# A change to a kernel

A Trainium2 kernel in raw Bass. Each change is traced through the code before it is run; then its result is given, and at the end why.

## The inputs

From the reference program:

~~~python
D_MODEL = 1024
BATCH = 1
SEQ = 256
DEPTH = 2
GMLP_GROUPS = 8
GMLP_GROUP_DIM = 64
GMLP_WIDTH = GMLP_GROUPS * GMLP_GROUP_DIM
CHUNK = 128
MLA_HEADS = 8
QK_NOPE_DIM = 64
QK_ROPE_DIM = 32
V_HEAD_DIM = 64
Q_LORA_RANK = 384
KV_LORA_RANK = 256
QK_HEAD_DIM = QK_NOPE_DIM + QK_ROPE_DIM
MLA_WIDTH = MLA_HEADS * V_HEAD_DIM
ROPE_THETA = 10000.0
Q_BLOCK = 128
IN_SPLITS = (
    GMLP_WIDTH,
    2 * GMLP_WIDTH,
    2 * GMLP_WIDTH + Q_LORA_RANK,
    2 * GMLP_WIDTH + Q_LORA_RANK + KV_LORA_RANK,
    2 * GMLP_WIDTH + Q_LORA_RANK + KV_LORA_RANK + QK_ROPE_DIM,
    2 * GMLP_WIDTH + Q_LORA_RANK + KV_LORA_RANK + QK_ROPE_DIM + D_MODEL,
)
IN_TOTAL = 2 * GMLP_WIDTH + Q_LORA_RANK + KV_LORA_RANK + QK_ROPE_DIM + 2 * D_MODEL
DENSE_FF = 2752
N_EXPERTS = 8
TOP_K = 2
EXPERT_FF = 3584
MOE_BLOCK = 128
N_DENSE = (DEPTH + 1) // 2
N_MOE = DEPTH // 2
EPS = 1e-6
kernel_name = "hybrid_gmlp_mla_moe_block"
_drawn_inputs = setup_inputs
def setup_inputs(seed: int = 0) -> dict:
    key = jax.random.key(seed)
    ks = iter(jax.random.split(key, 32))
    L, D = DEPTH, D_MODEL
    def nrm(shape, scale):
        return jax.random.normal(next(ks), shape, jnp.float32) * scale
    return {
        "x": nrm((BATCH, SEQ, D), 1.0),
        "c": nrm((BATCH, D), 1.0),
        "positions": jnp.broadcast_to(jnp.arange(SEQ, dtype=jnp.int32)[None, :], (BATCH, SEQ)),
        "ada_w": nrm((L, D, 6 * D), D ** -0.5),
        "ada_b": nrm((L, 6 * D), 0.02),
        "norm_mix_pre": 1.0 + nrm((L, D), 0.05),
        "norm_mix_post": 1.0 + nrm((L, D), 0.05),
        "norm_ffn_pre": 1.0 + nrm((L, D), 0.05),
        "norm_ffn_post": 1.0 + nrm((L, D), 0.05),
        "w_in": nrm((L, D, IN_TOTAL), D ** -0.5),
        "gmlp_ln_g": 1.0 + nrm((L, GMLP_WIDTH), 0.05),
        "gmlp_ln_b": nrm((L, GMLP_WIDTH), 0.02),
        "gmlp_ws": nrm((L, GMLP_GROUPS, CHUNK, CHUNK), CHUNK ** -0.5),
        "gmlp_bs": 1.0 + nrm((L, GMLP_GROUPS, CHUNK), 0.02),
        "mla_q_norm": 1.0 + nrm((L, Q_LORA_RANK), 0.05),
        "mla_w_uq": nrm((L, Q_LORA_RANK, MLA_HEADS * QK_HEAD_DIM), Q_LORA_RANK ** -0.5),
        "mla_kv_norm": 1.0 + nrm((L, KV_LORA_RANK), 0.05),
        "mla_w_ukv": nrm((L, KV_LORA_RANK, MLA_HEADS * (QK_NOPE_DIM + V_HEAD_DIM)), KV_LORA_RANK ** -0.5),
        "w_branch_a": nrm((L, GMLP_WIDTH, D), GMLP_WIDTH ** -0.5),
        "w_branch_b": nrm((L, MLA_WIDTH, D), MLA_WIDTH ** -0.5),
        "w_out": nrm((L, D, D), D ** -0.5),
        "ffn_w_gate": nrm((N_DENSE, D, DENSE_FF), D ** -0.5),
        "ffn_w_up": nrm((N_DENSE, D, DENSE_FF), D ** -0.5),
        "ffn_w_down": nrm((N_DENSE, DENSE_FF, D), DENSE_FF ** -0.5),
        "moe_router": nrm((N_MOE, D, N_EXPERTS), D ** -0.5),
        "moe_router_bias": nrm((N_MOE, N_EXPERTS), 0.01),
        "moe_w1": nrm((N_MOE, N_EXPERTS, D, EXPERT_FF), D ** -0.5),
        "moe_w3": nrm((N_MOE, N_EXPERTS, D, EXPERT_FF), D ** -0.5),
        "moe_w2": nrm((N_MOE, N_EXPERTS, EXPERT_FF, D), EXPERT_FF ** -0.5),
    }
def setup_inputs(seed=0):
    import zlib
    import numpy as np
    out = dict(_drawn_inputs(seed))
    spreads = {}
    factors = {'mla_q_norm': 5.888, 'gmlp_ln_b': 2.67}
    for name, (base, spread) in spreads.items():
        noise = np.random.default_rng([zlib.crc32(name.encode()), seed]).standard_normal(out[name].shape)
        drawn = base * np.exp(spread * noise) if base else spread * noise
        out[name] = __import__('jax').numpy.asarray(drawn.astype(out[name].dtype))
    for name, factor in factors.items():
        out[name] = (out[name] * factor).astype(out[name].dtype)
    return out
~~~

## The kernel

This version passes the check below. Parts that the changes do not touch are left out, as marked.

~~~python
from contextlib import ExitStack
import numpy as np
import concourse.bass as bass
from concourse import mybir
P = 128
D = 1024
SEQ = 256
T = SEQ // P
K = D // P
L = 2
GROUPS, GDIM = 8, 64
GW = GROUPS * GDIM
# ... lines 13 to 22 left out
FF_TILES = [(g, c) for g, w in enumerate(FF_SIZES) for c in range((w + P - 1) // P)]
# ... lines 24 to 28 left out
EXPERTS = 8
# ... lines 30 to 35 left out
NRAW, NHIGH, NLOW = 5, 5, 4
EXTRA = 2
# ... lines 38 to 45 left out
i32 = mybir.dt.int32
ALU = mybir.AluOpType
ACT = mybir.ActivationFunctionType
AX = mybir.AxisListType.X
# ... lines 50 to 63 left out
UNIT_AT = {u: i for i, u in enumerate(UNIT_ORDER)}
# ... lines 65 to 80 left out
def ffn_chunks():
    out = []
    for j, w in enumerate(FF_SIZES):
        at = FF_SIZES[:j].count(w)
        for kind in ("fg", "fu"):
# ... lines 86 to 90 left out
CHUNK = {name: s for s, (name, _, _, _) in enumerate(WEIGHTS)}
# ... lines 92 to 99 left out
def stream():
    out = [("first", 0, k) for k in range(K)]
    for s in range(PLAIN, NW):
        for a, (_, _, at) in enumerate(ADA_AT):
# ... lines 104 to 108 left out
RAW_OF = {(kind, n, q): r for r, (kind, n, q) in enumerate(STREAM)}
NR = len(STREAM)
def raw_ring():
    out, free, fills, last = [], list(range(NRAW)), [0] * (NRAW + EXTRA), [None] * (NRAW + EXTRA)
    for r in range(NR + ITEMS * PER_ITEM):
        c = r - NR
        if c == JOIN:
            free = list(range(NRAW, NRAW + EXTRA)) + free
        slot = free.pop(0)
        if not (slot >= NRAW and c >= LEAVE):
# ... lines 119 to 126 left out
RING = raw_ring()
LAST_IN = [max(r for r, (s, _, _) in enumerate(RING) if s == slot) for slot in range(NRAW + EXTRA)]
GATES = [(l, v) for l, v in ADA if v in (G_M, G_F)]
def spot(kind, g, half=1):
# ... lines 131 to 141 left out
    return out
LAST = [(PER_ITEM - 2 + h, "w2", NG - 1, h) for h in range(2)]
# ... lines 144 to 149 stand in the diff
    out, at = [], [0, 0]
    for n in range(UNITS_ALL):
        small = n in SMALL_AT
        item, g = divmod(at[small], NG)
        out.append((LARGE + item if small else item, g))
# ... lines 155 to 159 left out
END = LARGE - 1
SMALL = [i >= LARGE for i, _ in UNITS]
# ... lines 162 to 164 left out
PREP_OF = {i: p for p, i in enumerate(PREPS)}
# ... lines 166 to 170 left out
GATHERED = {i: sum((o >= LARGE) == (i >= LARGE) for o in PREPS[1:p + 1]) for p, i in enumerate(PREPS)}
FINISHED = {i: f + 1 for f, i in enumerate(FINISH)}
# ... lines 173 to 179 stand in the diff
    kin = [o for o in order[:j] if (o >= LARGE) == (i >= LARGE)]
    return kin[-1] if kin else None
# ... lines 182 to 200 left out
def build(nc, A, out):
    with ExitStack() as ctx:
        def sb(name, shape, dt=f32):
            return ctx.enter_context(nc.sbuf_tensor(name, shape, dt))
        def sem(name):
            return ctx.enter_context(nc.semaphore(name))
        raw = sb("raw", [P, NRAW, CH])
        hi = sb("hi", [P, NHIGH, CH], f32r)
        lo = sb("lo", [P, NLOW, CH], f32r)
        x = sb("x_tok", [P, T, D])
        r2 = sb("r2", [P, T * D])
        r3 = sb("r3", [P, T * D])
        r4 = sb("r4", [P, 4 * 512])
        r5 = sb("r5", [P, T * HEADS * VD])
        r6 = sb("r6", [P, 2 * HEADS * SEQ])
        r7 = sb("r7", [P, D])
        gate_m = sb("gate_m", [P, D])
        cbc = sb("c_rows", [P, D])
        hTh, hTl = (sb(n, [P, K, SEQ], f32r) for n in ("hT_hi", "hT_lo"))
        bTh, bTl = (sb(n, [P, K, SEQ], f32r) for n in ("bT_hi", "bT_lo"))
# ... lines 221 to 225 left out
        before = sb("before", [P, P])
# ... lines 227 to 241 left out
        pos_tab, gate_tab = (sb(n, [P, T, ITEMS]) for n in ("pos_tab", "gate_tab"))
        pg = sb("pg", [P, T])
# ... lines 244 to 253 stand in the diff
        msy, msx = (sb(n, [P, T, 2]) for n in ("mean_sq_y", "mean_sq_x"))
        ps = ctx.enter_context(nc.psum_tensor("ps", [P, 8, 512], f32))
# ... lines 256 to 258 left out
        scratch = r3[:, 0:T * D].rearrange("p (t d) -> p t d", t=T)
        scratch_m = r5[:, :].rearrange("p (c s) -> p c s", c=2)
        hf = r3[:, 0:K * SEQ].rearrange("p (k s) -> p k s", k=K)
        h0 = r2[:, 0:K * SEQ].rearrange("p (k s) -> p k s", k=K)
# ... lines 263 to 269 left out
        qT = r6[0:QKD, 0:HEADS * SEQ].rearrange("p (h s) -> p h s", h=HEADS)
        kT = r6[0:QKD, HEADS * SEQ:2 * HEADS * SEQ].rearrange("p (h s) -> p h s", h=HEADS)
        ln_g, ln_b = r6[:, HEADS * SEQ:HEADS * SEQ + GW], r6[:, HEADS * SEQ + GW:HEADS * SEQ + 2 * GW]
        o_tok = r6[:, 0:T * GW].rearrange("p (t d) -> p t d", t=T)
# ... lines 274 to 280 stand in the diff
        c_row = r7[0:1, :]
        x_scaled = r7[:, :].rearrange("p (t d) -> p t d", t=T)
        early = [r4[:, 320:320 + 2 * (QR + KVR + ROPE)], r3[:, 0:2 * GW], r6[:, 0:1344], r3[:, 1024:1024 + 2 * GW],
                 r6[:, 1344:2688], r5[:, 0:2 * GW], r6[:, 2688:4032], gate_m[:, 0:2 * GW]]
        diag = r4[:, 4 * 512 - T * P:].rearrange("p (t s) -> p t s", t=T)
        slots_i, eidx_i = r4[:, 0:P].bitcast(i32), r4[:, P:P + EXPERTS].bitcast(i32)
        tok_i = r4[:, P + EXPERTS:P + EXPERTS + T].bitcast(i32)
# ... lines 288 to 293 left out
        stack = r2[:, 1280:1280 + HALF_CAP]
        slots_s = r2[:, 1344:1344 + P]
        x_rows_of = {False: cbc, True: gate_m}
        x_staged = {False: r3[:, 0:K * P].rearrange("p (k s) -> p k s", k=K),
                    True: r3[:, 1536:1536 + K * HALF_CAP].rearrange("p (k s) -> p k s", k=K)}
        y_rows = {False: r5[:, :], True: gate_m[:, :]}
        def x_pair(i):
            if i >= LARGE:
                both = (bTh, bTl)[(i - LARGE) % 2]
                return both[:, :, P:P + HALF_CAP], both[:, :, P + HALF_CAP:2 * P]
            at = slice((i % 2) * P, (i % 2 + 1) * P)
            return hTh[:, :, at], hTl[:, :, at]
        def x_both(i):
            return (bTh, bTl)[(i - LARGE) % 2][:, :, P:2 * P]
        h_both = bTh[:, 4:8, 0:P]
        def large_slots(n):
            return slice(4, 8) if n == UNITS_ALL - 1 else slice(0, 4)
        def raw_of(r, e=CH):
            slot = RING[r][0]
            return raw[:, slot, 0:e] if slot < NRAW else r6[:, (slot - NRAW) * CH:(slot - NRAW) * CH + e]
# ... lines 314 to 321 left out
        def hslots(g):
            return slice(4 * (g % 2), 4 * (g % 2) + 4)
# ... lines 324 to 328 left out
        def col(at, n=1):
# ... lines 330 to 333 left out
        raw_full = [sem(f"raw_full{i}") for i in range(NRAW + EXTRA)]
# ... lines 335 to 340 left out
        raw_done = sem("raw_done")
# ... lines 342 to 369 left out
        first_hot, idx_full, idx_ready = sem("first_hot"), sem("idx_full"), sem("idx_ready")
        xr_full, xr_act, xr_dve = sem("xr_full"), sem("xr_act"), sem("xr_dve")
        bw_ready, bw_full, ov_ready, hot0_ready, x0_act = (sem(n) for n in ("bw_ready", "bw_full", "ov_ready", "hot0_ready", "x0_act"))
# ... lines 373 to 379 stand in the diff
        v_step, v_loop, v_rows = sem("v_step"), sem("v_loop"), sem("v_rows")
        p_step = sem("p_step")
        block = ctx.enter_context(nc.Block())
        @block.sync
        def _(sp):
            sp.dma_start(c_row, A["c"]).then_inc(c_in, 16)
            for t in range(T):
                sp.dma_start(x[:, t, :], A["x"][0, t * P:(t + 1) * P, :]).then_inc(x_in[t], 16)
            def slot_free(r):
                slot, fill, before_ = RING[r]
# ... lines 390 to 396 stand in the diff
                _, t, (a, b), _ = WEIGHTS[s]
                sp.dma_start(early[s], A[t][a, b]).then_inc(early_in[s], 16)
            def first_pair(kk, arrived):
                for s in range(2):
                    _, t, (a, b), e = WEIGHTS[s]
                    at = slice(kk * e // 2, (kk + 1) * e // 2)
                    sp.dma_start(early[s][:, at], A[t][a, b][:, at]).then_inc(arrived[s], 16)
            for r, (kind, n, q) in enumerate(STREAM):
                slot_free(r)
                if kind == "first" and q < 2:
                    sp.dma_start(raw[:, q, 0:D], A["w_first"][q, :, 0:D]).then_inc(half_in[q], 16)
                    sp.dma_start(raw[:, q, D:CH], A["w_first"][q, :, D:CH]).then_inc(raw_full[q], 16)
                    if q == 0:
                        sp.dma_start(cols[:, :], A["cols"]).then_inc(consts_in, 16)
# ... lines 411 to 414 left out
                elif kind == "ada":
# ... lines 416 to 420 left out
                sp.dma_start(raw_of(r, e), src).then_inc(raw_full[RING[r][0]], 16)
                if kind == "first":
                    early_load(q)
            def moe_load(r, kind, e, g, half):
                slot_free(r)
                src = A["moe_" + kind]
                src = src[e, g, half] if isinstance(e, int) else \
                    src[bass.ds(e, 1), g, half, :, :].rearrange("e p n -> p (e n)")
                sp.dma_start(raw_of(r), src).then_inc(raw_full[RING[r][0]], 16)
# ... lines 430 to 438 left out
            for n, (i, g) in enumerate(UNITS):
                if g == 0 and i:
                    sp.wait_ge(experts_ready, 1)
                    expert[i] = sp.value_load(info[0:1, i:i + 1], min_val=0, max_val=EXPERTS - 1)
# ... lines 443 to 446 left out
            def store(n):
                for i, (t, half) in enumerate(((1, 0), (1, 1), (0, 0), (0, 1))):
                    sp.wait_ge(o_done, 4 * n + i + 1)
                    at = slice(half * 512, (half + 1) * 512)
                    sp.dma_start(out[0, t * P:(t + 1) * P, at], o_sb[:, t, at]).then_inc(out_done, 16)
                sp.wait_ge(out_done, 64 * (n + 1))
            sp.wait_ge(route_ready, 1)
            spare = sp.value_load(info[0:1, ITEMS:ITEMS + 1], min_val=0, max_val=SPARE)
            store(0)
            with sp.If(spare > 0):
                for i in range(EXPERTS, ITEMS):
                    with sp.If(spare > i - EXPERTS):
                        item_loads(i, sp.value_load(info[0:1, i:i + 1], min_val=0, max_val=EXPERTS - 1))
                store(1)
        @block.gpsimd
        def _(pool):
            def load_ws(l):
                pool.dma_start(r7[:, :], A["ws"][l]).then_inc(ws_in, 16)
            def load_ln(l):
                pool.dma_start(ln_g, A["ln_g"][l:l + 1].to_broadcast([P, GW])).then_inc(ln_in, 16)
                pool.dma_start(ln_b, A["ln_b"][l:l + 1].to_broadcast([P, GW])).then_inc(ln_in, 16)
            def spread_gate(g, dst, s):
# ... lines 469 to 471 left out
                pool.dma_start(dst[:, :], gate_rows[g:g + 1].rearrange("o p k -> o (p k)").to_broadcast([P, D])).then_inc(s, 16)
# ... lines 473 to 482 left out
            for j in range(SPARE):
                pool.memset(spare_no[:, j, :], float(j)).then_inc(p_step, 1)
            for f in range(HALF):
                value = float(np.float32(1.0) / np.float32(THETA) ** np.float32(2.0 * f / ROPE))
# ... lines 487 to 489 left out
            pool.iota(tok_i, pattern=[[P, T]], base=0, channel_multiplier=1).then_inc(p_step, 1)
            pool.memset(vals[:, :, :], 1.0).then_inc(p_step, 1)
# ... lines 492 to 510 left out
            C1 = 6.28125
            C2 = float(np.round((TWO_PI - C1) * 2 ** 20) / 2 ** 20)
            C3 = float(TWO_PI - C1 - C2)
# ... lines 514 to 521 stand in the diff
                m = pool.tensor_scalar(ang[:, t, :], inv[:, :], posf[:, t:t + 1], None, ALU.mult)
            link(m)
            for dst, quarter in ((cosT, 0.25), (sinT, 0.0)):
# ... lines 525 to 549 left out
            pool.wait_ge(z_full, 2 * T)
            spread_gate(3, gate_f, gate_f_in)
# ... lines 552 to 558 stand in the diff
            pool.tensor_copy(slots_s[:, HALF_CAP:P], slots[:, 0:HALF_CAP]).then_inc(small_ready, 1)
            pool.tensor_tensor(stack, ident[:, 0:HALF_CAP], ident[:, HALF_CAP:P], ALU.add).then_inc(small_ready, 1)
            pool.wait_ge(xn_out, 16)
            def gather_rows(i):
                p, before_ = PREP_OF[i], same_kind_before(PREPS[1:], i)
                pool.wait_ge(idx_ready, p + 1)
                if before_ is not None:
                    pool.wait_ge(m_gath, 2 * PREP_OF[before_] + 2)
                if i >= LARGE and PREP_OF[i] > 4:
                    pool.wait_ge(rows_out, ROWS_OUT[before_ - 1])
                rows_each = P if i < LARGE else HALF_CAP
                pool.indirect_dma_start(out=x_rows_of[i >= LARGE][0:rows_each, :], out_offset=None, in_=rows_x,
                                        in_offset=bass.IndirectOffsetOnAxis(ap=sidx[0:rows_each, i:i + 1], axis=0),
                                        bounds_check=SEQ - 1, oob_is_err=False).then_inc(rows_in[i >= LARGE], 16)
            def scatter_rows(i):
# ... lines 574 to 584 stand in the diff
                if n in FINISH_AT:
                    scatter_rows(FINISH_AT[n])
# ... lines 587 to 592 stand in the diff
            def hi_part(s):
                r = RAW_OF["w", s, 0]
# ... lines 595 to 627 left out
            def square_half(src, half, acc):
                act.activation(scratch_m[:, half, :], src, ACT.Square, scale=D ** -0.5, accum_out=acc[:, half:half + 1]).then_inc(sq_done, 1)
# ... lines 630 to 670 left out
            def h_first(k):
# ... lines 672 to 674 left out
                act.activation(h0[:, k, :], ps[:, X_FIRST[b], (k % 2) * SEQ:(k % 2 + 1) * SEQ], ACT.Identity,
# ... lines 676 to 685 left out
            def mixer(l):
# ... lines 687 to 713 left out
                for kk in range(LATC):
                    act.wait_ge(latT_full, 3 * l + kk // 2 + 1)
                    at = COL_QN + l * QC + kk if kk < QC else COL_KVN + l * KC + kk - QC
                    act.activation(bTh[:, kk, :], ps[:, [5, 6, 0][kk // 2], (kk % 2) * SEQ:(kk % 2 + 1) * SEQ],
# ... lines 718 to 745 left out
                def exps(u):
                    heads, keys = (4, P) if u < 2 else (2, SEQ)
# ... lines 748 to 758 left out
                def sigmoid(name):
# ... lines 760 to 764 left out
                    act.activation(S[:, at:at + 2, half * SEQ:(half + 1) * SEQ],
# ... lines 766 to 796 left out
            def ffn():
# ... lines 798 to 806 left out
                for j, w in enumerate(FF_SIZES):
# ... lines 808 to 834 left out
            for t in range(T):
                m = act.activation(xn[:, t, :], x[:, t, :], ACT.Identity, scale=rstd[:, T + t:T + t + 1])
# ... lines 837 to 863 left out
            def rows_hi(i, h):
# ... lines 865 to 869 left out
                act.activation(x_pair(i)[0][:, k, :], x_staged[i >= LARGE][:, k, :], ACT.Copy).then_inc(m_xh, 1)
# ... lines 871 to 876 left out
            def small_hi(n):
                act.wait_ge(m_sm, N_SMALL[n + 1])
                act.activation(h_both[:, :, 0:HALF_CAP], h_small, ACT.Copy).then_inc(m_hh, 1)
            def weighted_y(i):
                small, before_ = i >= LARGE, same_kind_before(FINISH, i)
                act.wait_ge(used, NW + unit_chunk(FINAL[i], "w2", 1) + 1)
                if before_ is not None:
                    act.wait_ge(rows_out, ROWS_OUT[before_])
# ... lines 885 to 887 left out
                act.activation(y_rows[small].rearrange("p (c s) -> p c s", c=2), ps[:, bank:bank + 2, :], ACT.Identity,
                               scale=held[:, i, 2:3]).then_inc(m_yc, 1)
            def up_done(n, kind):
                act.wait_ge(used, NW + unit_chunk(n, kind, 1) + 1)
            def unit(n):
# ... lines 893 to 914 left out
                if (i, g) == (END, 3):
                    act.wait_ge(m_gt, 1)
                    act.activation(r4[:, 512:512 + SEQ], ps[:, 3, 0:SEQ], ACT.Copy).then_inc(m_gtc, 1)
# ... lines 918 to 935 left out
            def spare_item(i):
# ... lines 937 to 943 left out
                for g in range(NG):
# ... lines 945 to 950 left out
                    if g == 3:
                        act.wait_ge(m_gt, i - (EXPERTS - 2))
                        act.activation(r4[:, 512:512 + SEQ], ps[:, 7, 0:SEQ], ACT.Copy).then_inc(m_gtc, 1)
# ... lines 954 to 957 left out
            def drain(i):
                if i < EXPERTS:
                    act.wait_ge(rows_out, ROWS_OUT[same_kind_before(FINISH + [END], END)])
# ... lines 961 to 964 left out
            def y_half(q):
                act.activation(scratch[:, q // 2, (q % 2) * 512:(q % 2 + 1) * 512], y_exp[:, q // 2, (q % 2) * 512:(q % 2 + 1) * 512],
                               ACT.Square, scale=D ** -0.5, accum_out=ms[:, q:q + 1]).then_inc(sq_done, 1)
# ... lines 968 to 993 left out
        def _(dve):
# ... lines 995 to 1000 left out
            def ada_quarter(a, q):
# ... lines 1002 to 1008 left out
                m.then_inc(raw_done, 1)
                dve.wait_ge(raw_done, r + 1)
# ... lines 1011 to 1034 left out
            def first_block(k):
# ... lines 1036 to 1043 left out
                first_sum(k, 1, sc).then_inc(raw_done, 1)
                dve.wait_ge(raw_done, RAW_OF["first", 0, k] + 1)
# ... lines 1046 to 1055 left out
            def lo_part(s):
# ... lines 1057 to 1060 left out
                dve.tensor_tensor(low_of(s, e), raw_of(r, e), high_of(s, e).bitcast(f32), ALU.subtract).then_inc(raw_done, 1)
# ... lines 1062 to 1077 left out
            def moe_lo(*chunks):
                for c in chunks:
# ... lines 1080 to 1082 left out
                    dve.tensor_tensor(low_of(s), raw_of(r), high_of(s).bitcast(f32), ALU.subtract).then_inc(raw_done, 1)
# ... lines 1084 to 1110 left out
            def mixed(n, t, last, gate):
# ... lines 1112 to 1115 left out
                for half in (1, 0):
                    if half == 0:
                        guard(msy[:, t, :])
                    at = slice(half * 512, (half + 1) * 512)
# ... lines 1120 to 1122 left out
            def residual_half(n, t, half):
                at = slice(half * 512, (half + 1) * 512)
# ... lines 1125 to 1131 left out
            def turned(t):
# ... lines 1133 to 1137 left out
                else:
                    for half in range(2):
                        at = slice(half * 512, (half + 1) * 512)
# ... lines 1141 to 1171 left out
            for t in range(T):
                dve.wait_ge(x_in[t], 16)
                dve.scalar_tensor_tensor(y_sb[:, t, :], x[:, t, :], 1.0 / D, x[:, t, :], ALU.mult, ALU.mult,
# ... lines 1175 to 1185 left out
            def mixer(l):
# ... lines 1187 to 1199 left out
                for kk in range(LATC):
                    dve.wait_ge(latTh_ready, LATC * l + min(kk - kk % 2 + 2, LATC))
                    at = COL_QN + l * QC + kk if kk < QC else COL_KVN + l * KC + kk - QC
                    dve.scalar_tensor_tensor(bTl[:, kk, :], ps[:, [5, 6, 0][kk // 2], (kk % 2) * SEQ:(kk % 2 + 1) * SEQ],
# ... lines 1204 to 1230 left out
                cb, sbc = (z[:, :, :].unsqueeze(2).to_broadcast(shape) for z in (cosT, sinT))
# ... lines 1232 to 1239 left out
                for t in range(T):
                    m = dve.tensor_copy(k_tok[:, t, :, NOPE:QKD],
                                        qk[:, t, HEADS, NOPE:QKD].unsqueeze(1).to_broadcast([P, HEADS, ROPE]))
# ... lines 1243 to 1254 left out
                def soft(u):
                    heads, keys = (4, P) if u < 2 else (2, SEQ)
# ... lines 1257 to 1261 left out
                    mb = mask[:, 2 * P - keys:2 * P].unsqueeze(1).to_broadcast([P, heads, keys])
                    dve.tensor_tensor(sv, ps[:, S_BANK[u], :].rearrange("p (h s) -> p h s", h=heads), mb, ALU.add).then_inc(s_ready, 1)
                    dve.wait_ge(s_ready, n)
                    link(dve.reduce_max(mx[:, u, 0:heads], sv, AX))
                    dve.tensor_scalar(nmx[:, u, 0:heads], mx[:, u, 0:heads], -(QKD ** -0.5), None, ALU.mult).then_inc(nmx_ready, 1)
                def scale_o(t):
# ... lines 1268 to 1274 left out
                    dve.tensor_tensor(o_tok[:, t, :].rearrange("p (h d) -> p h d", h=HEADS), ps[:, 2, :].rearrange("p (h d) -> p h d", h=HEADS),
                                      rinv[:, t, :].unsqueeze(2).to_broadcast([P, HEADS, VD]), ALU.mult).then_inc(o_ready, 1)
                def branch_lo(i):
                    t = i % T
                    dve.wait_ge(brTh_ready, 4 * l + i + 1)
                    dst = slice(4 * (i // T), 4 * (i // T) + 4), slice(t * P, (t + 1) * P)
# ... lines 1281 to 1298 left out
                for j in range(4):
# ... lines 1300 to 1304 left out
                    for m_ in range(2):
# ... lines 1306 to 1308 left out
                        dve.tensor_tensor(merged[:, mm, :], sg[:, 0:SEQ], sg[:, SEQ:2 * SEQ], ALU.add).then_inc(mg_done, 1)
# ... lines 1310 to 1313 left out
            def ffn():
                def hidden_rows_lo(j):
                    slots = 4 * (j % 2), (FF_SIZES[j] + P - 1) // P
                    for t in range(T):
                        dve.wait_ge(hbh_ready, T * j + t + 1)
                        at = slice(slots[0], slots[0] + slots[1]), slice(t * P, (t + 1) * P)
                        dve.tensor_tensor(bTl[:, at[0], at[1]], ps[:, FU_BANK[t], 0:slots[1] * P].rearrange("p (c s) -> p c s", c=slots[1]),
                                          bTh[:, at[0], at[1]].bitcast(f32), ALU.subtract).then_inc(hb_ready, 1)
                for j, w in enumerate(FF_SIZES):
# ... lines 1323 to 1337 left out
            E = EXPERTS
            at = [0]
            def tile(*shape):
                n = int(np.prod(shape))
                v = r4[:, 1024 + at[0]:1024 + at[0] + n]
                at[0] += n
                return v.rearrange("p (a b) -> p a b", a=shape[0]) if len(shape) == 2 else (
                    v.rearrange("p (a b c) -> p a b c", a=shape[0], b=shape[1]) if len(shape) == 3 else v)
            ex, sel, lg, rank = tile(T, E), tile(T, E), tile(T, E), tile(T, E)
# ... lines 1347 to 1349 left out
            cmp, eq = tile(T, E, E), tile(T, E, E)
            ov, orank, ee, one, which, w3 = tile(E), tile(E), tile(E, E), tile(SPARE, E), tile(SPARE, E), tile(T, SPARE, E)
# ... lines 1352 to 1357 stand in the diff
            dve.tensor_tensor(wra, wr, AB[:, 3, 0, :].unsqueeze(2).to_broadcast([P, K, E]), ALU.mult)
            dve.reduce_sum(bw, wrb.rearrange("p k e -> p e k"), AX).then_inc(bw_ready, 1)
            moe_lo(0, 1)
            def top_two(t):
                dve.wait_ge(router_full, t + 1)
                link(dve.scalar_tensor_tensor(lg[:, t, :], ps[:, R_BANK[t], 0:E], rstd[:, T + t:T + t + 1], base, ALU.mult, ALU.add))
                other = lg[:, t, :].unsqueeze(1).to_broadcast([P, E, E])
                own = lg[:, t, :].unsqueeze(2).to_broadcast([P, E, E])
# ... lines 1366 to 1369 left out
                link(dve.reduce_sum(rank[:, t, :], cmp[:, t], AX))
                dve.tensor_scalar(sel[:, t, :], rank[:, t, :], 1.5, None, ALU.is_lt).then_inc(sel_ready, 1)
# ... lines 1372 to 1400 left out
            link(dve.reduce_max(small[:, 0:T], lg, AX))
# ... lines 1402 to 1406 left out
            def gates():
                dve.wait_ge(ex_done, 1)
                link(dve.tensor_tensor(ex, ex, sel, ALU.mult))
                link(dve.reduce_sum(small[:, T:2 * T], ex, AX))
# ... lines 1411 to 1419 left out
            def expert_ranks():
                link(dve.tensor_scalar(orank, cnt, 0.0, None, ALU.add))
                link(dve.tensor_scalar(orank[:, 0:1], orank[:, 0:1], 4.0 * SEQ, None, ALU.add))
                other = orank.unsqueeze(1).to_broadcast([P, E, E])
                own = orank.unsqueeze(2).to_broadcast([P, E, E])
# ... lines 1425 to 1428 left out
                link(dve.reduce_sum(order, cmp[:, 0], AX))
            def expert_order():
                link(dve.tensor_tensor(perm, order.unsqueeze(1).to_broadcast([P, E, E]),
                                       eidx[:, :].unsqueeze(2).to_broadcast([P, E, E]), ALU.is_equal))
                link(dve.tensor_tensor(ee, perm, eidx[:, :].unsqueeze(1).to_broadcast([P, E, E]), ALU.mult))
                link(dve.reduce_sum(info_f[:, 0:E], ee, AX))
                dve.tensor_copy(info[:, 0:E], info_f[:, 0:E]).then_inc(experts_ready, 1)
# ... lines 1436 to 1446 stand in the diff
                link(dve.tensor_scalar(capx, order, LARGE - 0.5, float(HALF_CAP), ALU.is_lt, ALU.mult))
                link(dve.tensor_tensor(ov, cnt, capx, ALU.subtract))
                link(dve.tensor_scalar(ov, ov, HALF_CAP + 0.5, None, ALU.is_gt))
# ... lines 1450 to 1452 left out
            def spare_ranks():
                link(dve.reduce_sum(info_f[:, ITEMS:ITEMS + 1], ov, AX))
                link(dve.tensor_tensor(ee, lt_mask[:, :, :], ov.unsqueeze(1).to_broadcast([P, E, E]), ALU.mult))
                link(dve.reduce_sum(orank, ee, AX))
                link(dve.tensor_tensor(one, spare_no[:, :, :], orank.unsqueeze(1).to_broadcast([P, SPARE, E]), ALU.is_equal))
            def spare_experts():
                link(dve.tensor_tensor(one, one, ov.unsqueeze(1).to_broadcast([P, SPARE, E]), ALU.mult))
                link(dve.tensor_tensor(which, one, eidx[:, :].unsqueeze(1).to_broadcast([P, SPARE, E]), ALU.mult))
                dve.reduce_sum(info_f[:, E:ITEMS], which, AX)
                for t in range(T):
                    m = dve.scalar_tensor_tensor(w3[:, t], over[:, t, :].unsqueeze(1).to_broadcast([P, SPARE, E]), 1.0 - HALF_CAP,
                                                 one, ALU.add, ALU.mult)
                link(m)
            def spare_tables():
                link(dve.reduce_sum(pos_tab[:, :, E:ITEMS], w3, AX))
                link(dve.tensor_scalar(pos_tab[:, :, E:ITEMS], pos_tab[:, :, E:ITEMS], -1.0, None, ALU.add))
                for t in range(T):
                    m = dve.tensor_tensor(w3[:, t], gate_x[:, t, :].unsqueeze(1).to_broadcast([P, SPARE, E]), one, ALU.mult)
                link(m)
                link(dve.reduce_sum(gate_tab[:, :, E:ITEMS], w3, AX))
# ... lines 1473 to 1477 left out
            def gate_hot(t):
                return dve.tensor_scalar(r4[:, 256 + t * P:256 + (t + 1) * P], slots[:, :], pg[:, t:t + 1], vals[:, t, 2:3],
                                         ALU.is_equal, ALU.mult)
            def picked(i, p):
                dve.tensor_copy(pg[:, :], pos_tab[:, :, i:i + 1].rearrange("p t o -> p (t o)"))
                dve.tensor_copy(vals[:, :, 2], gate_tab[:, :, i:i + 1].rearrange("p t o -> p (t o)")).then_inc(v_loop, 1)
# ... lines 1484 to 1489 stand in the diff
                for t in range(T):
                    m = one_hot(t, 1.0, i >= LARGE)
# ... lines 1492 to 1500 left out
            def rows(i):
                p = PREP_OF[i]
                bank = 7 if p < 3 else 3
                dve.wait_ge(idx_full, p + 1)
                dve.tensor_copy(held[:, i, :], ps[:, bank, 0:4]).then_inc(v_rows, 1)
# ... lines 1506 to 1512 stand in the diff
                    k = 4 * h + kk
                    m = dve.tensor_scalar(r3[:, k * P:(k + 1) * P], ps[:, 6 if h else 7, kk * P:(kk + 1) * P],
# ... lines 1515 to 1520 left out
            def rows_lo(i, h):
                dve.wait_ge(m_xh, 2 * PREP_OF[i] + h - 1)
                k = slice(4 * h, 4 * h + 4)
                high, low = x_pair(i)
                dve.tensor_tensor(low[:, k, :], x_staged[i >= LARGE][:, k, :], high[:, k, :].bitcast(f32), ALU.subtract).then_inc(m_x, 1)
# ... lines 1526 to 1540 left out
            def small_lo(n):
                dve.wait_ge(m_hh, n + 1)
                dve.tensor_tensor(h_both[:, :, HALF_CAP:P], h_small, h_both[:, :, 0:HALF_CAP].bitcast(f32), ALU.subtract).then_inc(m_h, 1)
# ... lines 1544 to 1548 left out
            def spare_hidden_lo(i, g):
                dve.wait_ge(m_hh, i * NG + g + 1)
                dve.tensor_tensor(bTl[:, hslots(g), 0:P], ps[:, 6, :].rearrange("p (c s) -> p c s", c=4),
# ... lines 1552 to 1560 stand in the diff
            TABLES = {0: expert_ranks, 1: expert_order, 2: item_tables, 4: overflow, 5: spare_ranks, 6: spare_experts, 7: spare_tables}
            def first_x():
# ... lines 1563 to 1573 left out
                link(dve.tensor_copy(pg[:, :], slot_x[:, :, 0]))
                for t in range(T):
# ... lines 1576 to 1581 stand in the diff
                i, g = UNITS[n]
                b = max(6 * n - 2, 0)
# ... lines 1584 to 1602 left out
                elif not SMALL[n]:
# ... lines 1604 to 1643 left out
            def gated(t):
                return dve.tensor_tensor(y_sb[:, t, :], y_exp[:, t, :], gate_f[:, :], ALU.mult)
            def last_residual(t):
                for half in range(2):
                    at = slice(half * 512, (half + 1) * 512)
                    dve.scalar_tensor_tensor(o_sb[:, t, at], y_sb[:, t, at], rstd[:, t:t + 1], x[:, t, at],
                                             ALU.mult, ALU.add).then_inc(o_done, 1)
# ... lines 1651 to 1656 stand in the diff
            y_inverse(0)
            add_y(EXPERTS - 1, 3, DRAIN[3])
# ... lines 1659 to 1681 left out
        def _(pe):
# ... lines 1683 to 1686 left out
            def chunk(name):
                s = CHUNK[name]
                pe.wait_ge(raw_done, RAW_OF["w", s, 0] + 1)
# ... lines 1690 to 1706 left out
            def pair_turn(b):
# ... lines 1708 to 1712 left out
                for k in (2 * b, 2 * b + 1):
                    for t in range(T):
                        at = (k % 2) * SEQ + t * P
# ... lines 1716 to 1739 left out
            def token_part(name, l, h, t, first=False):
                width, banks = {"cq": (QR, CQ_BANK), "kr": (KVR + ROPE, KR_BANK), "v": (GW, V_BANK), "u": (GW, U_BANK)}[name]
                wh, wl = chunk(f"m{l}.{name}{h}")
                for kk in range(4):
# ... lines 1744 to 1746 left out
                    w = slice(kk * width, (kk + 1) * width)
# ... lines 1748 to 1768 left out
            def mixer(l):
# ... lines 1770 to 1794 left out
                for kk in range(LATC):
                    for t in range(T):
                        m = pe.transpose(ps[:, [5, 6, 0][kk // 2], (kk % 2) * SEQ + t * P:(kk % 2) * SEQ + (t + 1) * P],
# ... lines 1798 to 1807 left out
                for h in range(2):
                    wh, wl = chunk(f"m{l}.uq{h}")
                    for t in range(T):
                        for kk in range(QC):
                            w = slice(kk * QR, (kk + 1) * QR)
# ... lines 1813 to 1822 left out
                for half in range(2):
                    for t in range(T):
# ... lines 1825 to 1829 left out
                        for kk in range(KC):
                            w = slice(kk * D + half * 512, kk * D + (half + 1) * 512)
# ... lines 1832 to 1836 left out
                def turn_q(j):
                    for hh in range(2):
                        for t in range(T):
                            m = pe.transpose(ps[0:QKD, QT_BANK[j], hh * SEQ + t * P:hh * SEQ + (t + 1) * P],
                                             qk[:, t, 2 * j + hh, :], ident[:, :])
                    m.then_inc(qT_full, 1)
                def turn_k(j):
                    for hh in range(2):
                        for t in range(T):
                            m = pe.transpose(ps[0:QKD, KT_BANK[j], hh * SEQ + t * P:hh * SEQ + (t + 1) * P],
# ... lines 1847 to 1863 left out
                def scores(u):
                    t, heads = (0, range(4 * u, 4 * u + 4)) if u < 2 else (1, (2 * u - 4, 2 * u - 3))
                    keys = (t + 1) * P
                    for n, h in enumerate(heads):
# ... lines 1868 to 1892 left out
                def gate(name, m_):
                    wh, wl = chunk(f"m{l}.{name}")
                    for k in range(K):
                        w = slice(k * 2 * P + m_ * P, k * 2 * P + (m_ + 1) * P)
                        m = three(ps[:, GATE_BANK[name], m_ * SEQ:(m_ + 1) * SEQ], wh[:, w], wl[:, w], hTh[:, k, :], hTl[:, k, :],
# ... lines 1898 to 1900 left out
                def branch(j):
                    wh, wl = chunk(f"m{l}.ab{j}")
                    for m_ in range(2):
                        for k in range(K):
                            w = slice(k * 2 * P + m_ * P, k * 2 * P + (m_ + 1) * P)
# ... lines 1906 to 2091 left out
            def slot_rows(i):
# ... lines 2093 to 2095 left out
                else:
                    pe.wait_ge(m_pos, p + 1)
                    pe.wait_ge(idx_ready, p)
# ... lines 2099 to 2103 left out
            def turn_rows(i, h):
                p = PREP_OF[i]
                pe.wait_ge(rows_in[i >= LARGE], 16 * GATHERED[i])
# ... lines 2107 to 2111 left out
            def moe_part(c):
                r, s = NR + c, NW + c
                pe.wait_ge(raw_done, r + 1)
# ... lines 2115 to 2155 left out
            def unit_down(n, turn_next=False, last=False):
                i, g = UNITS[n]
                small = SMALL[n]
                if g == 0:
# ... lines 2160 to 2162 left out
                    elif small:
                        pe.wait_ge(idx_ready, 3)
# ... lines 2165 to 2351 left out
~~~

## The check

Each version is built for the chip and then run in the instruction-level simulator with its race detector on. The run must end, and the outputs must be finite and agree with the reference within bounds. A version can fail by a data race, a semaphore race, a deadlock, NaN or inf, wrong values, a read of memory that it has not written, or a refusal by the build. The simulator fills memory that was never written with NaN and refuses most reads of bytes that still belong to an earlier tile. The race detector takes semaphore waits and drains, with what follows from them, as order. Queue order serves between TensorE's matmuls and transposes, except in the row-tile case below; on another engine it does not order a compute instruction's write after an earlier compute instruction's read, whatever the distance. It also counts as data races, when nothing orders them, two engines on one PSUM bank and 32-partition quadrant, reads included; two matmuls from different row tiles of one tiling mode into one bank and quadrant; and two Pool instructions in which different Q7 cores both read or both write the same 16 partitions, the cores being counted from each operand's start partition. A wait on an engine's compute instruction covers its earlier compute instructions. Most reads of SBUF or PSUM bytes last written under another tensor's name are refused, padding included.

## Change 1, to the kernel above

~~~diff
--- before.py
+++ after.py
@@ -144,6 +144,7 @@
 DRAIN = (7, 0, 1, 2)
 LARGE = 5
 HALF_CAP = P // 2
+K_TOP = 2
 UNITS_ALL = EXPERTS * NG
 SMALL_AT = [7 + 9 * k // 4 for k in range((EXPERTS - LARGE) * NG)]
 def units():
@@ -173,7 +174,7 @@
 FINISH_AT = {FINAL[i] + 2: i for i in FINISH}
 ROWS_OUT = {}
 for _i in FINISH:
-    ROWS_OUT[_i] = max(ROWS_OUT.values(), default=16) + (32 if _i >= LARGE else 16)
+    ROWS_OUT[_i] = max(ROWS_OUT.values(), default=16 * K_TOP) + (32 if _i >= LARGE else 16)
 ALL_ROWS = max(ROWS_OUT.values())
 def same_kind_before(order, i):
     j = order.index(i)
@@ -244,10 +245,10 @@
         vals = sb("slot_vals", [P, T, 4])
         held = sb("slot_held", [P, EXPERTS, 4])
         dump, ndump = sb("dump_row", [P, 1]), sb("neg_dump_row", [P, 1])
-        sidx = sb("token_row", [P, EXPERTS], i32)
+        sidx, yidx = (sb(n, [P, EXPERTS], i32) for n in ("token_row", "choice_row"))
         srow = sb("scatter_row_f", [P, 1])
         rows_x = nc.dram_tensor("rows_x", [SEQ, D], f32, kind="Internal").ap()
-        rows_y = nc.dram_tensor("rows_y", [SEQ + P, D], f32, kind="Internal").ap()
+        rows_y = nc.dram_tensor("rows_y", [K_TOP * SEQ + P, D], f32, kind="Internal").ap()
         gate_rows = nc.dram_tensor("gate_rows", [len(GATES), P, K], f32, kind="Internal").ap()
         info = sb("info", [P, ITEMS + 1], i32)
         gv = sb("ada_gate", [P, len(GATES), K])
@@ -274,7 +275,7 @@
         merged = r6[:, HEADS * SEQ:2 * HEADS * SEQ].rearrange("p (k s) -> p k s", k=K)
         y_exp = r6[:, 0:T * D].rearrange("p (t d) -> p t d", t=T)
         xn = r6[:, T * D:2 * T * D].rearrange("p (t d) -> p t d", t=T)
-        o_sb = xn
+        o_sb = y_second = xn
         x_rows = cbc
         ws = r7[:, :].rearrange("p (g t) -> p g t", g=GROUPS)
         gate_f = r7
@@ -373,7 +374,7 @@
         x0_dve, x0_high, x0_low = sem("x0_dve"), sem("x0_high"), sem("x0_low")
         ym_done, xh_done, hf_dve, hbt_full, rs_ready = (sem(n) for n in ("ym_done", "xh_done", "hf_dve", "hbt_full", "rs_ready"))
         rows_in = {False: sem("rows_in_large"), True: sem("rows_in_small")}
-        rows_out, y_in = sem("rows_out"), sem("y_in")
+        rows_out, y_in, y_whole = sem("rows_out"), sem("y_in"), sem("y_whole")
         m_up, m_st, m_sm = sem("m_up"), sem("m_st"), sem("m_sm")
         small_ready, experts_ready = sem("small_ready"), sem("experts_ready")
         o_done, out_done = sem("o_done"), sem("out_done")
@@ -390,7 +391,7 @@
                 if before_ is not None:
                     sp.wait_ge(raw_done, before_ + 1)
                 elif slot == NRAW:
-                    sp.wait_ge(rows_out, 16)
+                    sp.wait_ge(rows_out, 16 * K_TOP)
                 elif slot == NRAW + 1:
                     sp.wait_ge(xn_out, 16)
             def early_load(s):
@@ -514,8 +515,8 @@
             BIG = 1.5 * 2.0 ** 23
             LIMIT = float(np.nextafter(np.float32(np.pi), np.float32(0)))
             pool.tensor_copy(vals[:, :, 0], tok_i)
-            pool.tensor_scalar(dump[:, :], tok_i[:, 0:1], float(SEQ), None, ALU.add)
-            pool.tensor_scalar(ndump[:, :], tok_i[:, 0:1], -1.0, -float(SEQ), ALU.mult, ALU.add)
+            pool.tensor_scalar(dump[:, :], tok_i[:, 0:1], float(K_TOP * SEQ), None, ALU.add)
+            pool.tensor_scalar(ndump[:, :], tok_i[:, 0:1], -1.0, -float(K_TOP * SEQ), ALU.mult, ALU.add)
             pool.wait_ge(consts_in, 16)
             link(pool.tensor_copy(posf[:, :], col(COL_AT, T).bitcast(i32)))
             for t in range(T):
@@ -552,7 +553,8 @@
             pool.wait_ge(mt_ready, 2 * T)
             pool.memset(r6[:, 0:T * D], 0.0).then_inc(y_zero, 1)
             pool.wait_ge(y_zero, 1)
-            pool.dma_start(rows_y[0:SEQ].rearrange("(t p) d -> p t d", p=P), y_exp).then_inc(rows_out, 16)
+            for c in range(K_TOP):
+                pool.dma_start(rows_y[c * SEQ:(c + 1) * SEQ].rearrange("(t p) d -> p t d", p=P), y_exp).then_inc(rows_out, 16)
             pool.wait_ge(xn_ready, 1)
             pool.dma_start(rows_x.rearrange("(t p) d -> p t d", p=P), xn).then_inc(xn_out, 16)
             pool.tensor_copy(slots_s[:, 0:HALF_CAP], slots[:, 0:HALF_CAP]).then_inc(small_ready, 1)
@@ -574,11 +576,14 @@
                 f = FINISHED[i]
                 pool.wait_ge(m_yc, f)
                 rows_each = P if i < LARGE else HALF_CAP
-                halves = [slice(at, at + rows_each) for at in range(0, P, rows_each)]
-                for h, at in enumerate(halves):
-                    pool.wait_ge(rows_out, ROWS_OUT[i] - 16 * (len(halves) - h))
-                    pool.indirect_dma_start(out=rows_y, out_offset=bass.IndirectOffsetOnAxis(ap=sidx[0:rows_each, i:i + 1], axis=0),
-                                            in_=y_rows[i >= LARGE][at, :], in_offset=None, compute_op=ALU.add).then_inc(rows_out, 16)
+                pool.wait_ge(rows_out, ROWS_OUT[i] - (16 if i < LARGE else 32))
+                pool.indirect_dma_start(out=rows_y, out_offset=bass.IndirectOffsetOnAxis(ap=yidx[0:rows_each, i:i + 1], axis=0),
+                                        in_=y_rows[i >= LARGE][0:rows_each, :], in_offset=None,
+                                        bounds_check=K_TOP * SEQ - 1, oob_is_err=False).then_inc(rows_out, 16)
+                if i >= LARGE:
+                    pool.wait_ge(rows_out, ROWS_OUT[i] - 16)
+                    pool.indirect_dma_start(out=rows_y, out_offset=bass.IndirectOffsetOnAxis(ap=yidx[0:HALF_CAP, i:i + 1], axis=0),
+                                            in_=y_rows[True][HALF_CAP:P, :], in_offset=None, compute_op=ALU.add).then_inc(rows_out, 16)
             for n in range(UNITS_ALL):
                 if n in ROWS_AT:
                     gather_rows(ROWS_AT[n])
@@ -587,6 +592,8 @@
             pool.wait_ge(rows_out, ALL_ROWS)
             pool.wait_ge(raw_done, LAST_IN[NRAW] + 1)
             pool.dma_start(y_exp, rows_y[0:SEQ].rearrange("(t p) d -> p t d", p=P)).then_inc(y_in, 16)
+            pool.wait_ge(raw_done, LAST_IN[NRAW + 1] + 1)
+            pool.dma_start(y_second, rows_y[SEQ:K_TOP * SEQ].rearrange("(t p) d -> p t d", p=P)).then_inc(y_in, 16)
         @block.scalar
         def _(act):
             done = [PLAIN]
@@ -1352,6 +1359,7 @@
             info_f = tile(ITEMS + 1)
             slot_x, gate_x, over = tile(T, E), tile(T, E), tile(T, E)
             cnt, order, capx, perm = tile(E), tile(E), tile(E), tile(E, E)
+            which_choice, choice_tab = tile(T, E, E), tile(T, E)
             wr = col(COL_WR, K * E).rearrange("p (k e) -> p k e", k=K)
             link(dve.tensor_tensor(wrb, wr, AB[:, 3, 1, :].unsqueeze(2).to_broadcast([P, K, E]), ALU.mult))
             dve.memset(r4[:, 1024 + 4 * T * E + 2 * K * E:1024 + 4 * T * E + 3 * K * E], 0.0)
@@ -1436,11 +1444,13 @@
                 dve.wait_ge(experts_ready, 1)
                 for t in range(T):
                     dve.tensor_tensor(cmp[:, t], perm, slot_x[:, t, :].unsqueeze(1).to_broadcast([P, E, E]), ALU.mult)
+                    dve.tensor_tensor(which_choice[:, t], perm, rank[:, t, :].unsqueeze(1).to_broadcast([P, E, E]), ALU.mult)
                     m = dve.tensor_tensor(eq[:, t], perm, gate_x[:, t, :].unsqueeze(1).to_broadcast([P, E, E]), ALU.mult)
                 link(m)
             def item_tables():
                 for t in range(T):
                     dve.reduce_sum(pos_tab[:, t, 0:E], cmp[:, t], AX)
+                    dve.reduce_sum(choice_tab[:, t, :], which_choice[:, t], AX)
                     m = dve.reduce_sum(gate_tab[:, t, 0:E], eq[:, t], AX)
                 link(m)
             def overflow():
@@ -1484,6 +1494,7 @@
                 dve.wait_ge(v_loop, p + 1)
             def select(i):
                 p = PREP_OF[i]
+                dve.tensor_scalar(vals[:, :, 3], choice_tab[:, :, i], float(SEQ), None, ALU.mult)
                 picked(i, p)
                 if i >= LARGE:
                     dve.wait_ge(small_ready, 3)
@@ -1506,7 +1517,8 @@
                 dve.wait_ge(v_rows, 2 * p + 1)
                 dve.scalar_tensor_tensor(srow[:, :], held[:, i, 1:2], ndump[:, :], held[:, i, 0:1], ALU.mult, ALU.add).then_inc(v_rows, 1)
                 dve.wait_ge(v_rows, 2 * p + 2)
-                dve.tensor_scalar(sidx[:, i:i + 1], srow[:, :], dump[:, :], None, ALU.add).then_inc(idx_ready, 1)
+                dve.tensor_scalar(sidx[:, i:i + 1], srow[:, :], dump[:, :], None, ALU.add)
+                dve.tensor_scalar(yidx[:, i:i + 1], srow[:, :], dump[:, :], held[:, i, 3:4], ALU.add, ALU.add).then_inc(idx_ready, 1)
             def spare_gathered(i, h):
                 dve.wait_ge(m_gath, i * 2 + h + 1)
                 for kk in range(4):
@@ -1552,9 +1564,7 @@
                                   bTh[:, hslots(g), 0:P].bitcast(f32), ALU.subtract).then_inc(m_h, 1)
             def add_y(i, q, bank=7):
                 ya = y_exp[:, q // 2, (q % 2) * 512:(q % 2 + 1) * 512]
-                if q == 0 and i < EXPERTS:
-                    dve.wait_ge(y_in, 16)
-                elif q == 0:
+                if q == 0 and i >= EXPERTS:
                     dve.wait_ge(m_acc, (i - (EXPERTS - 1)) * 4)
                 dve.wait_ge(m_sc, (i - (EXPERTS - 1)) * 4 + q + 1)
                 dve.tensor_tensor(ya, ya, ps[:, bank, :], ALU.add).then_inc(m_acc, 1)
@@ -1576,6 +1586,7 @@
                     m = one_hot(t, 1.0)
                 m.then_inc(first_hot, 1)
                 gates()
+                dve.tensor_scalar(vals[:, :, 3], rank[:, :, 0], float(SEQ), None, ALU.mult)
                 dve.tensor_copy(vals[:, :, 2], gate_x[:, :, 0]).then_inc(v_loop, 1)
                 dve.wait_ge(v_loop, 1)
             def unit(n):
@@ -1651,6 +1662,9 @@
             first_x()
             for n in range(UNITS_ALL):
                 unit(n)
+            dve.wait_ge(y_in, 16 * K_TOP)
+            dve.tensor_tensor(y_exp, y_exp, y_second, ALU.add).then_inc(y_whole, 1)
+            dve.wait_ge(y_whole, 1)
             dve.wait_ge(gate_f_in, 16 * L)
             for q in range(3):
                 add_y(EXPERTS - 1, q, DRAIN[q])
~~~

### Trace

1. Hunks in order.
- `K_TOP = 2`. The `ROWS_OUT` base goes from 16 to 32.
- `yidx` is a new [P, 8] i32 tensor, and `rows_y` grows from 384 to 640 rows.
- `y_second` aliases `xn`/`o_sb` (r6 columns 2048 to 4095). Semaphore `y_whole` is new.
- SP's first fill of slot NRAW waits for 32.
- `dump`/`ndump` use 512.
- Two zero DMAs fill `rows_y[0:512]`.
- The scatter is plain with a bounds check, followed for small items by an accumulate.
- A second return DMA fills `y_second`.
- Tiles `which_choice` and `choice_tab` join r4.
- Products and sums for them go into the two table steps.
- `vals[:, :, 3]` is written in `select` and `first_x`.
- `yidx` is written in `rows`.
- The `y_in` wait moves out of `add_y` to before the drain, together with an addition.

2. Index arithmetic. A filled slot has held = (token, 1, gate, 256·rank). Then `srow` = token − (512+p), and `sidx` = token. `yidx` = token + 0 or 256, so at most 511. An empty slot has held all zero, so both indices are 512+p. The gather's `bounds_check=SEQ - 1` still skips it. The plain scatter's bound of 511 skips it too. The accumulate has no bound, but p is at most 63 there, giving row 575 of 640. In bounds.

3. Do the accumulates touch unwritten rows? Rows 512 to 575 are never zeroed, so an add there reads unwritten DRAM. The earlier code zeroed only `rows_y[0:SEQ]` and accumulated empty slots into 256+p, also never zeroed, and that version is stated to pass. Nothing loads rows from 512 up: the return loads take 0:256 and 256:512. Any NaN there stays there.

4. Is a plain write enough where an add stood? `sel` is rank < 1.5, so a selected token has rank 0 or 1, one expert each. Each row (token, rank) therefore belongs to one expert and one item slot. Overflow tokens go through `add_y` in SBUF, and item 4 (END) is drained the same way. A small item has two 64-row halves for one set of rows; the first overwrites a zero row and the second adds. The sum of the two planes is the wanted total.

5. `rows_out` by hand. Zero DMAs: 32. First large item: ROWS_OUT is 48, waits 32, ends at 48. A small item after a value v has ROWS_OUT v+32, waits v, ends at v+16; the accumulate waits `ROWS_OUT[i] - 16` = v+16 and ends at v+32. Every wait is a full total with all earlier DMAs counted, so two zero DMAs sharing the semaphore cannot meet it early. SP's wait for slot NRAW is 32, so both reads of `y_exp` finish before the raw load overwrites it. ACT waits `ROWS_OUT[before_]`, shifted alike.

6. Who writes `yidx` before the scatter? The `idx_ready` increment now sits on the `yidx` instruction, and `sidx` is earlier on DVE, so a wait covers both. `held[:, i, 3:4]` comes from the copy of `ps[:, bank, 0:4]`, waited through `v_rows`. Its two pointer scalars, `dump` and `held`, are both fp32, as one instruction requires. The int32 output receives exact small integers.

7. Column 3 of `vals`. Pool's `memset(vals, 1.0)` covered it, as it covered column 2. In `select` the new write precedes `picked`, whose own column-2 write has no wait in front of it; whatever ordered that against PE's read of the previous item stands before `select` as well. The `v_loop` increment on the column-2 copy covers column 3 by completion order. In `first_x` the same holds, and expert 0 is item 0 because `orank[:, 0:1]` gains 1024. `rank[:, :, 0]` is then the right column.

8. Table steps. `which_choice[:, t] = perm * rank` comes before the `eq` product whose last instance is linked, so `item_tables` reads finished data. `choice_tab` is reduced before the linked `gate_tab` reduction. `perm[i, e]` selects the expert of item i, so the sum is its rank. No printed line overwrites `rank` after `top_two`; the hidden lines cannot be checked.

9. Do the tiles fit in r4 columns 1024 to 2047? Known: 64 for the four T×E tiles, 192 up to the end of the zeroed range, 256 for `cmp` and `eq`, 80 for `ov`, `orank`, `ee`, then `one`, `which`, `w3`. At most three experts can overflow given 512 choices, so SPARE is probably 3, making 96, and `info_f` 12. Then 48 and 88. That gives 836; adding 128+16 gives 980. Hidden tiles would have to exceed 44 columns to break the slice. With SPARE 4 the total is 1013. Line 1349 is left out, so a risk remains. The `diag` alias (1792 up) was already overlapped by `order` and `perm`.

10. `y_second`. Its bytes are raw slot NRAW+1. Pool waits `raw_done` ≥ LAST_IN[NRAW+1]+1; the DVE low part subtracts ACT's high part, so ACT's read is ordered too. Can that wait deadlock, DVE now sitting at `y_in` 32? It needs that slot's last fill to lie in the main items, whose low parts `unit(n)` completes first. The slot is not recycled once c ≥ LEAVE, and `o_sb` in those bytes is stored before any spare load is issued, which points to a retirement in the main part. LEAVE itself is left out.

11. Drain. DVE waits 32, the full total of both return DMAs, adds into `y_exp`, and waits on `y_whole`. `add_y` and later `last_residual`, which writes `o_sb` over `y_second`, come behind that wait, so neither the read-after-write nor the write-after-read is bare. The old wait at q = 0 stood at the same place, so no new cycle with ACT or PE appears. Spare items keep their `m_acc` wait, and `y_exp` is not reloaded for them.

12. Weighing. No printed line yields a fault. The remaining doubts are the r4 tile total and the hidden LEAVE. The riskiest new access is the load into `y_second`, closed by `pool.wait_ge(raw_done, LAST_IN[NRAW + 1] + 1)` and by DVE's `wait_ge(y_in, 16 * K_TOP)`. The forecast is a pass.

Verdict before the run: it passes the check (chance of passing: 84 in 100).

### Result

The version passed the check.

## Why change 1 passed

A near version failed with a semaphore race:

~~~text
SemaphoreRace: SP (I-336) waits for semaphore $236 rows_out >= 16, which can be met by Pool (I-2079) (incremented it to 16) and also by Pool (I-2080) (incremented it to 32): on hardware the wait may pass after either.
~~~

From that version to this one:

~~~diff
--- before.py
+++ after.py
@@ -392,5 +392,5 @@
                     sp.wait_ge(raw_done, before_ + 1)
                 elif slot == NRAW:
-                    sp.wait_ge(rows_out, 16)
+                    sp.wait_ge(rows_out, 16 * K_TOP)
                 elif slot == NRAW + 1:
                     sp.wait_ge(xn_out, 16)
~~~

The easiest place to break was `rows_out`. The change sends two zero DMAs, `for c in range(K_TOP)`, both reading `y_exp` and each adding 16. SP's first fill of slot NRAW lands in `r6` from column 0, the bytes those DMAs read. `sp.wait_ge(rows_out, 16 * K_TOP)` asks for 32, the full total of both, so neither source can still be in use.

The near version kept `sp.wait_ge(rows_out, 16)`. Its message names exactly this: SP's wait for 16 can be met by I-2079 (incremented to 16) and also by I-2080 (incremented to 32). The two Pool instructions are the two zero DMAs, by the values reached. The checker's rule comes from the message. The DMA skill page gives the chip's side: increments of two DMAs in flight on one semaphore mix, so 16 may be reached before either has landed. The raw load could then replace zeros that a DMA still has to read.

The scatters follow the same count. `default=16 * K_TOP` makes their first wait 32, and each later wait asks for the full total so far. Rows are safe to overwrite because `sel` admits ranks 0 and 1 only, and `yidx` adds 256 times the rank, giving each token and choice its own row below 512.

The trace in hindsight. The forecast was right. Step 5 decided it: two increments of 16 and waits of 32 on both SP and Pool. Step 4 justified the plain scatter.

Step 9 has one detail that its own count does not bear out: "already overlapped by `order` and `perm`". By that count with SPARE 3, `order` occupies offsets 756 to 763, below `diag` at 768; `capx` (764 to 771) crosses into it and `perm` (772 to 835) lies inside it. Further tiles on the left-out lines, or a larger SPARE, would move `order` up into `diag`, so the printed code does not settle it. Its sums 836, 980 and 1013 recount correctly.

Step 9 rested on left-out tiles and a guessed SPARE, step 10 on the unseen LEAVE, step 7 on unseen order before `select`, step 8 on hidden lines for `rank`. The run settles these for the simulator, along with step 3's accumulates into unzeroed rows 512 to 575.

To carry over. When one DMA on a semaphore becomes several, recount every wait on it, on every queue, and require the full total wherever a buffer that those DMAs read is reused.
